# Two-layer hybrid step: attention, convolutions and routed experts on one NeuronCore

A Trainium2 kernel in raw Bass, and a series of changes to it. Each change is traced through the code, then its result is given.

The kernel runs a two-layer network step over 512 prompt tokens and 8 sequences of 4 sample tokens, with attention and convolution mixers followed by 32 routed experts. Each engine runs its own program: SP streams weights and expert rows, PE multiplies and transposes, Activation and DVE evaluate and evacuate PSUM, and Pool adds residuals and issues the indirect DMAs. For the experts, Pool scatters normalised rows into `x_dram`, where each expert owns a block of 64 rows; SP loads the blocks in pairs, and experts with more than 64 rows take extra passes in `further`. Expert outputs are stored to DRAM and gathered back per token through `idx`. Semaphore counts order the producers and consumers, and `meet` joins PE, Activation, DVE and Pool at the phase ends.

## The inputs

The reference program's inputs, by name, type and shape:

~~~text
x_prompt: float32 [1, 512, 1024]
x_sample: float32 [8, 4, 1024]
cache_k: float32 [1, 80, 128, 4, 128]
cache_v: float32 [1, 80, 128, 4, 128]
state_conv_b: float32 [1, 8, 30, 512]
state_conv_c: float32 [1, 8, 2, 1024]
page_table: int32 [8, 8]
c_prompt: float32 [1, 1024]
c_sample: float32 [8, 1024]
norm_mix_g: float32 [2, 1024]
norm_ffn_g: float32 [2, 1024]
w_ada: float32 [2, 1024, 6144]
b_ada: float32 [2, 6144]
w_in_a: float32 [1, 1024, 2560]
q_norm_g: float32 [1, 2, 64]
k_norm_g: float32 [1, 2, 64]
lam_q1: float32 [1, 64]
lam_k1: float32 [1, 64]
lam_q2: float32 [1, 64]
lam_k2: float32 [1, 64]
subln_g: float32 [1, 128]
convb_w: float32 [1, 31, 1, 512]
convb_b: float32 [1, 512]
convb_ln_g: float32 [1, 512]
convb_ln_b: float32 [1, 512]
w_out_a: float32 [1, 1024, 1024]
w_in_c: float32 [1, 1024, 3072]
convc_w: float32 [1, 3, 1, 1024]
w_out_c: float32 [1, 1024, 1024]
w_group: float32 [2, 1024, 4]
b_group: float32 [2, 4]
w_router: float32 [2, 1024, 32]
b_router: float32 [2, 32]
w_gate_up: float32 [2, 32, 1024, 1024]
w_down: float32 [2, 32, 512, 1024]
~~~

## The kernel

This version passes the check below. Parts that the changes do not touch are left out, as marked.

~~~python
from contextlib import ExitStack
import numpy as np
import concourse.bass as bass
from concourse import mybir
F32 = mybir.dt.float32
I32 = mybir.dt.int32
ALU = mybir.AluOpType
ACT = mybir.ActivationFunctionType
AX = mybir.AxisListType.X
P = 128
D = 1024
KD = D // P
TP, NSEQ, TS = 512, 8, 4
NS = NSEQ * TS
T = TP + NS
NT = TP // P + 1
LS = NT - 1
H, HD = 4, 64
PAST, PAGE = 1024, 128
NPG = PAST // PAGE
BW = 31
PAD = BW - 1
E, G, EG = 32, 4, 8
FE = 512
CAP = 64
NB = -(-T // CAP)
PAIRS = E // 2
XTRA = 2 * (2 * T // CAP)
XR = -(-(E + XTRA + NB - 1) * CAP // P) * P
BIG = 1e30
EPS = 1e-6
LAM_INIT = 0.2
NR = E + G
MODS = 6
SLOT = 4096
NSLOT = 6
C_ID, C_ONE, C_UP, C_I32, C_I32M, C_GRPM, C_I32N, C_ROW, C_FAR, C_PASS, C_EPS, C_SEL, NC = (
    np.cumsum([0, P, P, P, E, E, E, NT * E, E, E, NB - 1, 1, 2 * 4 * H]).tolist())
def expert_of(n):
    return EG * (n % G) + n // G
def constants():
    c = np.zeros((P, NC), np.float32)
    p = np.arange(P)
    turn = np.arange(E)
    c[:, C_ID:C_ID + P] = np.eye(P)
    c[:, C_ONE:C_ONE + P] = 1
    c[:, C_UP:C_UP + P] = p[:, None] < p[None, :]
    c[:, C_I32:C_I32 + E] = np.arange(E)
    c[:, C_I32M:C_I32M + E] = np.arange(E) - 99
    c[:, C_GRPM:C_GRPM + E] = np.arange(E) // EG - 99
    tok = p[:, None] + P * np.arange(NT)
    c[:, C_I32N:C_I32N + NT * E] = np.where(tok[:, :, None] < T, expert_of(turn) - 99, -1).reshape(P, -1)
    c[:, C_ROW:C_ROW + E] = CAP * turn
    c[:, C_FAR:C_FAR + E] = E * CAP - CAP - CAP * turn
    c[:, C_PASS:C_PASS + NB - 1] = CAP * np.arange(1, NB)
    c[:, C_EPS] = EPS
    r = np.arange(8 * H)
    for m in range(2):
        c[r, C_SEL + 16 * m + 4 * (r // 8) + r % 4] = (r // 4 % 2) == m
    return c
def slot_numbers():
    return np.tile(np.arange(NB * CAP, dtype=np.float32), (P, 1))
def prompt_bias():
    p, j = np.arange(P)[:, None], np.arange(TP)[None, :]
    dist = p - j + (TP - P)
    return np.stack([np.where(dist >= 0, -2.0 ** (-2 * (h + 1)) * dist, -BIG) for h in range(H)], 1).reshape(
        P, H * TP).astype(np.float32)
def sample_bias():
    r = np.arange(8 * H)
    slope, t = -2.0 ** (-2.0 * (r // 8 + 1)), r % 4
    past = slope[:, None] * (PAST + t[:, None] - np.arange(PAST)[None, :])
    key = np.arange(NS)
    new = []
    for b in range(NSEQ):
        dist = t[:, None] - (key % TS)[None, :]
        new.append(np.where((key[None, :] // TS == b) & (dist >= 0), slope[:, None] * dist, -BIG))
    return np.concatenate([past] + new, 1).astype(np.float32)
W_PRM, W_C, W_LAM = 0, 512, 1536
W_U, W_US, W_CV, W_V, W_RAW, W_SG = 0, 2168, 3256, 5432, 7992, 9528
W_N = W_SG + T
W_PT, W_E = W_RAW, W_CV
W_QB, W_S, W_PS, W_KT, W_QC, W_QN = 2168, 3256, 4312, 7992, 9016, 9144
W_SQ, W_RN = W_CV, W_V
W_VP, W_CG, W_Y3, W_VS, W_VK, W_VN, W_ST, W_SO = 0, 514, 1602, 2146, 2530, 2546, 3072, 4096
W_AP, W_BP, W_AS, W_BS = 0, 1024, 2048, 3072
R_LG, R_ME, R_HOT, R_CC, R_CUM, R_T, R_M2, R_PR, R_MH, R_TH, R_EX = (
    4096, 4280, 4440, 4760, 4920, 5112, 5272, 5432, 5592, 5912, 6168)
W_XG, W_XT, W_HH, W_HT, W_Y = 0, 2048, 4096, 4608, 5120
W_XG2, W_XT2, W_HH2, W_HT2, W_Y2, W_G2 = 6144, 7168, 7680, 7936, 8192, 8704
W_ROW = 2048
W_YB, W_G, W_GS = 2048, 6200, 7224
W_RA, W_RB = 9760, 9400
assert W_RA + KD * NS <= W_N and W_RB + KD * NS <= W_RA and R_EX + 6 * 48 <= W_RB and W_G2 + D <= W_RA
def hybrid_step(nc, a, o):
    with ExitStack() as ctx:
        def sb(name, shape, dt=F32):
            return ctx.enter_context(nc.sbuf_tensor(name, shape, dt))
        def sem(name):
            return ctx.enter_context(nc.semaphore(name))
        ring = sb("ring", [P, NSLOT, SLOT])
        X = sb("X", [P, NT, D])
        Hb = sb("Hb", [P, NT, D])
        hT = sb("hT", [P, KD, T])
        W = sb("W", [P, W_N])
        C = sb("C", [P, NC])
# ... lines 106 to 110 left out
        qkg = sb("qkg", [P, 2, P])
        lamw = sb("lamw", [P, 8])
        cT = sb("cT", [P, KD, 9])
        st = sb("st", [P, 96])
        cmb = sb("cmb", [8 * H, 32])
        pgt = sb("pgt", [1, NSEQ * NPG], I32)
        tab = [sb(f"tab{l}", [1, 2, E], I32) for l in range(2)]
        idx = sb("idx", [P, 2, NT], I32)
        wts = sb("wts", [P, 2, NT])
        late = sb("late", [P, 1])
        ps = ctx.enter_context(nc.psum_tensor("ps", [P, 8, 512], F32))
        x_dram = nc.dram_tensor("x_rows", (XR, D), F32).ap()
        ident, ones, upper = C[:, C_ID:C_ID + P], C[:, C_ONE:C_ONE + P], C[:, C_UP:C_UP + P]
        epsc = C[:, C_EPS:C_EPS + 1]
        bT = prm[:, 0:96]
        gT = prm[:, 96:128].rearrange("p (n c) -> p n c", c=KD)
        cbb, lng, lnb, subg = prm[:, 128:132], prm[:, 132:136], prm[:, 136:140], prm[:, 140:141]
        ccw = prm[:, 141:165].rearrange("p (w c) -> p w c", c=KD)
        cbw = prm[:, 165:289].rearrange("p (w c) -> p w c", c=4)
        neglam = lamw[:, 4:5]
        def w(at, *dims, rows=P):
            v = W[0:rows, at:at + int(np.prod(dims))]
            if len(dims) == 1:
                return v
            n = "abcd"[:len(dims)]
            return v.rearrange(f"p ({' '.join(n)}) -> p {' '.join(n)}", **dict(zip(n, dims)))
        def bank(b, *dims, rows=P, at=0):
            v = ps[0:rows, b, at:at + int(np.prod(dims))]
            if len(dims) == 1:
                return v
            n = "abcd"[:len(dims)]
            return v.rearrange(f"p ({' '.join(n)}) -> p {' '.join(n)}", **dict(zip(n, dims)))
        uT, uS = w(W_U, 4, PAD + TP), w(W_US, 4, NSEQ, PAD + TS)
        cv, V, raw, sg = w(W_CV, 4, T), w(W_V, NT, 512), w(W_RAW, 3, 512), w(W_SG, T)
        hflat = Hb[:, :, :].rearrange("p a b -> p (a b)")
        QT = hflat[:, 0:H * T].rearrange("p (h t) -> p h t", h=H)
        KT = hflat[:, H * T:2 * H * T].rearrange("p (h t) -> p h t", h=H)
# ... lines 148 to 151 left out
        hh, hhT, yh = w(W_HH, 2, 256), w(W_HT, 2, 2, P), w(W_Y, 2, 512)
        xg2, xT2 = w(W_XG2, D, rows=CAP), w(W_XT2, KD, CAP)
        hh2, hhT2, yh2 = w(W_HH2, 256), w(W_HT2, 2, P), w(W_Y2, 512)
        tflat = hT[:, :, :].rearrange("p c t -> p (c t)")
        def y_pair(i, k):
            at = 2 * i + k
            r = P if i < LS else NS
            if i < 2:
                return hflat[0:r, D * at:D * at + D]
            if i < LS:
                return W[0:r, D * (at - 4):D * (at - 4) + D]
            return tflat[0:r, D * (1 + k):D * (2 + k)]
        def y_rows(at):
            return x_dram[at, :].rearrange("s (z c) -> z s c", z=2)
        def rows(i):
            return P if i < LS else NS
        def toks(i):
            return slice(P * i, P * i + rows(i))
        def mod(l, m):
            return modT[:, MODS * KD * l + KD * m:MODS * KD * l + KD * m + KD, :]
        slot_in = [sem(f"slot_in{s}") for s in range(NSLOT)]
        slot_free = [sem(f"slot_free{s}") for s in range(NSLOT)]
        phase_end = sem("phase_end")
        S = {n: sem(n) for n in (
            "params_in x_in page_in stats_set c_silu c_tr c_ev row_ok row_tr prm_tr prm_ev lam_sum lam_exp ada_ev "
            "u_mm u_sig u_ok u_state st_tr st_ev conv un_ok uo_tr uo_ev "
            "tok_mm tok_copy tok_sq tok_ss tok_root tok_n tok_g tok_tr tok_ev kv_out "
            "bias_in at_s at_b at_m at_e at_p at_tr at_pt at_o at_ov "
            "qb_ok sp_q sp_kt sp_eva sp_evd sp_s sp_d sp_e sp_pt sp_ptev sp_ov "
            "on_sq on_mm on_root on_ok ln_mm ln_x ln_sq ln_root ln_n out_dma "
            "bch_mm cg_ok z_ok vs_in vs_tr vs_ok vo_tr vo_ok dve carried rows_set").split()}
        per_layer = dict(rms1_sum=NT, rms1_root=1, rms1_inv=1, rms2_sum=NT, rms2_root=1, xn_a=2, xn_d=3, tr1=KD + 1,
                         ev1a=4, ev1d=5, gate_mm=1, gate_ev=4, wo_mm=2 * NT, wo_mul=2 * NT, wo_add=2 * NT, bc_mm=1,
                         bc_ev=8, rep_ok=4, h_mul=NT, h_ok=NT, disp=32 * NT, tr2=KD + 1, ev2a=4, ev2d=5, lg_mm=1,
                         r_dif=1, r_exp=1, r_ok=1, cnt_mm=1, idx_ok=1, bounds=1, gate2_mm=1,
                         gate2_ev=4, y_w1=NT, y_mul=NT, y_add=NT)
        L = {n: sem(n) for n in per_layer}
        def layer_wait(eng, l, name, n):
            eng.wait_ge(L[name], per_layer[name] * l + n)
        M = {n: sem("m_" + n) for n in "xt_mm xa_ok xd_ok gu_mm silu_ok h_ok ht_mm ht_ok down_mm y_ok".split()}
        x_in, y_out = ([sem(f"{n}{j}") for j in range(2)] for n in ("x_rows_in", "y_rows_out"))
        y_in = [sem(f"y_pair_in{i}") for i in range(NT)]
        F = {n: sem("f_" + n) for n in "gathered products act dve stored".split()}
        AHEAD = 2
        seq = 16 * NPG
        in0 = [80 + 4 * seq] * 4 + [96, 80]
        in1 = [in0[s] + 16 * PAIRS + (32 if s < 2 else 16) for s in range(NSLOT)]
        base_in = [in0, in1]
        def linker(eng, name):
            n = [0]
            def link(ins):
                n[0] += 1
                ins.then_inc(S[name], 1)
                eng.wait_ge(S[name], n[0])
            return link
        def meet(eng, k):
            eng.drain().then_inc(phase_end, 1)
            eng.wait_ge(phase_end, 4 * (k + 1))
        def done(l, n):
            return n + (E * l + AHEAD + 1)
        def pdone(l, p):
            return p + (PAIRS * l + AHEAD + 1)
        def further(eng, l, e, one_pass):
            passes = eng.value_load(tab[l][0:1, 0, bass.ds(e, 1)], min_val=1, max_val=NB)
            with eng.If(passes > 1):
                before = eng.value_load(tab[l][0:1, 1, bass.ds(e, 1)], min_val=0, max_val=XTRA - 1)
                with eng.Fori(1, NB) as b:
                    with eng.If(passes > b):
                        one_pass(before + b)
                    eng.nop()
                eng.nop()
            eng.nop()
        def each_expert(eng, step):
            step(0, 0, 0, 0, first=True)
            with eng.Fori(0, 7) as q:
                step(4 * q + 1, 1, 2 * q, 0, nxt=(1, q, 2 * q + 1))
                step(4 * q + 2, 0, 2 * q + 1, 1)
                step(4 * q + 3, 1, 2 * q + 1, 1, nxt=(0, q + 1, 2 * q + 2))
                step(4 * q + 4, 0, 2 * q + 2, 0)
            step(E - 3, 1, 14, 0, nxt=(1, 7, 15))
            step(E - 2, 0, 15, 1)
            step(E - 1, 1, 15, 1)
        def carry(eng):
            eng.sem_inc(S["carried"], 1)
        block = ctx.enter_context(nc.Block())
        @block.sync
        def _(sp):
            def load(s, src):
                sp.dma_start(ring[:, s, :].rearrange("p (k n) -> p k n", k=KD), src).then_inc(slot_in[s], 16)
            ada = a["w_ada"].rearrange("l (k p) n -> l p k n", p=P)
            with sp.Fori(0, 2) as l:
                with sp.Fori(0, 2) as h:
                    for s in range(NSLOT):
                        sp.wait_ge(slot_free[s], 2 * l + h + 1)
# ... lines 246 to 257 left out
            sp.wait_ge(S["tok_mm"], 2 * NT)
            with sp.Fori(0, 4) as it:
                for s in range(4):
                    sp.wait_ge(S["page_in"], 16)
# ... lines 262 to 269 left out
            def experts(l):
                gu = a["w_gate_up"][l].rearrange("e (k p) n -> e p k n", p=P)
                dn = a["w_down"][l].rearrange("e (k p) n -> e p k n", p=P)
                def part(e, j, k):
                    src = gu[e, :, 4 * k:4 * k + 4, :] if k < 2 else dn[e, :, :, :]
                    sp.dma_start(ring[:, 3 * j + k, :].rearrange("p (k n) -> p k n", k=4), src).then_inc(
                        slot_in[3 * j + k], 16)
# ... lines 277 to 286 left out
                def rows_in(p, j):
                    sp.wait_ge(M["xt_mm"], pdone(l, p - 2))
                    sp.dma_start(xg[:, j, :], x_dram[bass.ds(P * p, P), :]).then_inc(x_in[j], 16)
                def rows_out(n, j):
                    sp.wait_ge(M["y_ok"], done(l, n))
                    sp.dma_start(y_rows(bass.ds(CAP * n, CAP)), yh[:, j, :]).then_inc(y_out[j], 16)
                def step(n, j, e, first=False, pair=None):
                    sp.wait_ge(M["ht_mm"], done(l, n))
                    part(e, j, 0)
                    part(e, j, 1)
                    if pair is not None:
                        rows_in(*pair)
                    if not first:
                        rows_out(n - 1, 1 - j)
                    sp.wait_ge(M["down_mm"], done(l, n))
                    part(e, j, 2)
                layer_wait(sp, l, "disp", 32 * NT)
# ... lines 304 to 306 left out
                def quad(q, last=False):
                    step(4 * q + 1, 1, 3 * EG + q)
                    step(4 * q + 2, 0, q + 1, pair=(2 * q + 3, 1))
                    step(4 * q + 3, 1, EG + q + 1)
                    step(4 * q + 4, 0, 2 * EG + q + 1, pair=None if last else (2 * q + 4, 0))
# ... lines 312 to 317 left out
                rows_out(E - 1, 1)
                sp.wait_ge(M["down_mm"], done(l, E - 1))
            experts(0)
            winc = a["w_in_c"][0].rearrange("(k p) n -> p k n", p=P)
# ... lines 322 to 330 left out
        def _(pe):
            mm, tr = nc.tensor.matmul, nc.tensor.transpose
            def tile8(s):
                return ring[:, s, :].rearrange("p (k n) -> p k n", k=KD)
# ... lines 335 to 345 left out
            def row_turns(it, s):
                n = NSLOT * it + s
                pe.wait_ge(S["row_ok"], n + 1)
                pe.wait_ge(S["ada_ev"], n + 1)
                carry(pe)
                for m in range(4):
                    x = tr(ps[:, 2 + s % 2, 9 * m:9 * m + 9], w(W_ROW, 2, 4, P, rows=9)[:, s % 2, m, :], ident[0:9, 0:9])
                x.then_inc(S["row_tr"], 1)
# ... lines 354 to 382 left out
            def spread(l, n, src, b0, at=W_RA):
                for c in range(KD):
                    mm(ps[:, b0 + c // 4, P * (c % 4):P * (c % 4) + P], src[:, c, 0:1].to_broadcast([P, P]), ident,
                       start=True, stop=True)
                layer_wait(pe, l, "rep_ok", n)
                for c in range(KD):
                    x = mm(ps[0:NS, b0 + 2 + c // 4, P * (c % 4):P * (c % 4) + P], w(at, KD, NS)[:, c, :], ident,
                           start=True, stop=True)
                return x
# ... lines 392 to 462 left out
            def scores(u):
                h, i = divmod(u, 4)
                if u >= 2:
                    pe.wait_ge(S["at_b"], 2 * (u - 1))
                for m in range(2):
                    x = mm(ps[:, 2 * (u % 2) + m, 0:P * (i + 1)], QT[HD * m:HD * m + HD, h, P * i:P * i + P],
                           KT[HD * m:HD * m + HD, h, 0:P * (i + 1)], start=True, stop=True)
                x.then_inc(S["at_s"], 1)
# ... lines 471 to 492 left out
            def key_turns(sk, q):
                for g in range(4):
                    at = 512 * (4 * (q // 4) + g) + P * (q % 4)
                    x = tr(ps[:, 3 + q % 2, P * g:P * g + P], ring[:, sk, at:at + P], ident)
                x.then_inc(S["sp_kt"], 1)
# ... lines 498 to 541 left out
            def ffn(l, k0):
                spread(l, 2, scT[:, 2 + l, :, :], 0)
                spread(l, 3, mod(l, 3), 4, W_RB).then_inc(L["bc_mm"], 1)
                layer_wait(pe, l, "bc_ev", 8)
                layer_wait(pe, l, "h_ok", NT)
                for c in range(KD):
                    if c >= 4:
# ... lines 549 to 569 left out
                def gate_up(xt, j, signal):
                    for k in range(KD):
                        at = ring[:, 3 * j + k // 4, D * (k % 4):D * (k % 4) + D].rearrange("p (g f) -> p g f", g=2)
                        for z in range(2):
                            x = mm(ps[CAP * z:CAP * z + CAP, 2 + j, :], xt[:, k, :], at[:, :, 256 * z:256 * z + 256],
                                   start=(k == 0), stop=(k == KD - 1))
                    x.then_inc(signal, 1)
                def h_turns(src, j, signal):
                    for k in range(2):
                        x = tr(ps[:, 4 + 3 * j, P * k:P * k + P], src[:, P * k:P * k + P], ident)
                    x.then_inc(signal, 1)
                def down(ht, j, signal):
                    for k in range(FE // P):
                        for z in range(2):
                            at = D * k + 512 * z
                            x = mm(ps[CAP * z:CAP * z + CAP, 5 + j, :], ht[:, k % 2, CAP * (k // 2):CAP * (k // 2) + CAP],
                                   ring[:, 3 * j + 2, at:at + 512], start=(k == 0), stop=(k == FE // P - 1))
                    x.then_inc(signal, 1)
                def pair_turns(lane, count, p):
                    pe.wait_ge(x_in[lane], count * 16 + (16 * (PAIRS // 2) * l + 16))
                    pe.wait_ge(M["xa_ok"], pdone(l, p - 1))
                    pe.wait_ge(M["xd_ok"], pdone(l, p - 1))
                    carry(pe)
                    for k in range(KD):
                        x = tr(ps[:, k // 4, P * (k % 4):P * (k % 4) + P], xg[:, lane, P * k:P * k + P], ident)
                    x.then_inc(M["xt_mm"], 1)
                def last_product(n, j, p):
                    pe.wait_ge(M["ht_ok"], done(l, n))
                    pe.wait_ge(slot_in[3 * j + 2], p * 16 + (base_in[l][3 * j + 2] + 16))
                    pe.wait_ge(M["y_ok"], done(l, n - 2))
                    carry(pe)
                    down(hhT[:, j], j, M["down_mm"])
                def step(n, j, p, lane, first=False, nxt=None):
                    pe.wait_ge(slot_in[3 * j], p * 16 + (base_in[l][3 * j] + 16))
                    pe.wait_ge(slot_in[3 * j + 1], p * 16 + (base_in[l][3 * j + 1] + 16))
                    pe.wait_ge(M["xa_ok"], pdone(l, p))
                    pe.wait_ge(M["xd_ok"], pdone(l, p))
                    pe.wait_ge(M["h_ok"], done(l, n - 2))
                    carry(pe)
                    gate_up(xT[:, lane, :, CAP * j:CAP * j + CAP], j, M["gu_mm"])
                    turned = p
                    if nxt is not None:
                        pair_turns(*nxt)
                        turned = nxt[2]
                    def one_pass(c):
                        pe.wait_ge(F["gathered"], c * 16)
                        pe.wait_ge(M["xa_ok"], pdone(l, turned))
                        carry(pe)
                        for k in range(KD):
                            x = tr(ps[:, 0, CAP * k:CAP * k + CAP], xg2[:, P * k:P * k + P], ident[0:CAP, 0:CAP])
                        x.then_inc(F["products"], 1)
                        pe.wait_ge(F["act"], c * 2 - 1)
                        pe.wait_ge(M["h_ok"], done(l, n))
                        gate_up(xT2, j, F["products"])
                        pe.wait_ge(F["dve"], c * 3 - 2)
                        pe.wait_ge(M["ht_ok"], done(l, n - 2))
                        h_turns(hh2, j, F["products"])
                        pe.wait_ge(F["dve"], c * 3 - 1)
                        pe.wait_ge(slot_in[3 * j + 2], p * 16 + (base_in[l][3 * j + 2] + 16))
                        pe.wait_ge(M["y_ok"], done(l, n - 2))
                        down(hhT2, j, F["products"])
                        pe.wait_ge(F["dve"], c * 3)
                        pe.wait_ge(F["act"], c * 2)
                    further(pe, l, n, one_pass)
                    if not first:
                        last_product(n - 1, 1 - j, p - 1 + j)
                    pe.wait_ge(M["h_ok"], done(l, n))
                    pe.wait_ge(M["ht_ok"], done(l, n - 2))
                    carry(pe)
                    h_turns(hh[:, j, :], j, M["ht_mm"])
                pair_turns(0, 0, 0)
                each_expert(pe, step)
# ... lines 642 to 677 left out
        def _(act):
            fn = nc.scalar.activation
            def copy(out, src, **k):
                return fn(out, src, ACT.Copy, **k)
            def ld(dst, src):
                act.dma_start(dst, src).then_inc(S["params_in"], 16)
# ... lines 684 to 703 left out
            for q, n in enumerate(("lam_q1", "lam_k1", "lam_q2", "lam_k2")):
                ld(w(W_LAM, 4, HD)[:, q, :], a[n].to_broadcast([P, HD]))
            for l in range(2):
                ld(rb[:, l, 0:G], a["b_group"][l:l + 1, :].to_broadcast([P, G]))
                ld(rb[:, l, G:NR], a["b_router"][l:l + 1, :].to_broadcast([P, E]))
                ld(wr[:, l, :, 0:G], a["w_group"][l].rearrange("(k p) n -> p k n", p=P))
                ld(wr[:, l, :, G:NR], a["w_router"][l].rearrange("(k p) n -> p k n", p=P))
# ... lines 711 to 715 left out
            fn(lamw[:, 2:4], lamw[:, 0:2], ACT.Exp).then_inc(S["lam_exp"], 1)
            with act.Fori(0, 4) as it:
                for s in range(NSLOT):
                    n = NSLOT * it + s
# ... lines 720 to 722 left out
            def root(out, src, n):
                return fn(out, src, ACT.Sqrt, scale=1.0 / n, bias=epsc[0:src.shape[0], :])
            def rms(l, r):
                for i in range(NT):
                    fn(Hb[0:rows(i), i, :], X[0:rows(i), i, :], ACT.Square,
                       accum_out=st[0:rows(i), i:i + 1]).then_inc(L[f"rms{r}_sum"], 1)
                layer_wait(act, l, f"rms{r}_sum", NT)
                root(st[:, 8:8 + NT], st[:, 0:NT], D).then_inc(L[f"rms{r}_root"], 1)
            def norm(l):
                rms(l, 1)
                layer_wait(act, l, "rms1_inv", 1)
                for i in range(2):
                    fn(Hb[:, i, :], X[:, i, :], ACT.Copy, scale=st[:, 16 + i:17 + i]).then_inc(L["xn_a"], 1)
            def norm_ev(l):
                for c in range(0, KD, 2):
                    layer_wait(act, l, "tr1", c + 1)
                    fn(hT[:, c, 0:TP], ps[:, c % 4, :], ACT.Identity, scale=scT[:, l, c, 0:1],
                       bias=mod(l, 0)[:, c, 0:1]).then_inc(L["ev1a"], 1)
            def gates(l, name, to=w(W_G, D), to_s=w(W_GS, D, rows=NS)):
                layer_wait(act, l, name + "_mm", 1)
                for z in range(2):
                    copy(to[:, 512 * z:512 * z + 512], ps[:, 4 + z, :]).then_inc(L[name + "_ev"], 1)
                    copy(to_s[:, 512 * z:512 * z + 512], ps[0:NS, 6 + z, :]).then_inc(L[name + "_ev"], 1)
            act.wait_ge(S["x_in"], 32)
            act.wait_ge(S["stats_set"], 1)
            norm(0)
            meet(act, 0)
            act.dma_start(x_dram.rearrange("(n p) d -> p n d", p=P), X[:, 0:1, :].to_broadcast([P, XR // P, D])).then_inc(
                S["rows_set"], 16)
            for r in range(2):
                act.dma_start(w(W_CV + 512 * r, 512, rows=120),
                              a["state_conv_b"][0, 4 * r:4 * r + 4].rearrange("s t c -> (s t) c")).then_inc(S["u_state"], 16)
            norm_ev(0)
            for m in range(4):
                act.wait_ge(S["u_mm"], m + 1)
                if m >= 1:
                    act.wait_ge(S["u_ok"], 2 * m)
                fn(sg[:, 0:TP], ps[:, 2 * (m % 2) + 1, :], ACT.Sigmoid).then_inc(S["u_sig"], 1)
                fn(sg[:, TP:T], ps[:, 4 + m % 2, NS:2 * NS], ACT.Sigmoid).then_inc(S["u_sig"], 1)
            def tok_ev(v):
                i, r = v % NT, rows(v % NT)
                act.wait_ge(S["tok_tr"], v + 1)
                fn((QT if v < NT else KT)[:, :, toks(i)], bank(6 + v % 2, H, P)[:, :, 0:r], ACT.Copy,
                   scale=HD ** -0.5 if v < NT else 1.0).then_inc(S["tok_ev"], 1)
# ... lines 767 to 811 left out
            meet(act, 2)
            act.dma_start(w(0, H * TP), a["prompt_bias"]).then_inc(S["bias_in"], 16)
            e = w(W_E, 4, TP)
            def exps(u):
                n = P * (u % 4 + 1)
                act.wait_ge(S["at_m"], u + 1)
                for m in range(2):
                    fn(e[:, 2 * (u % 2) + m, 0:n], e[:, 2 * (u % 2) + m, 0:n], ACT.Exp, bias=st[:, 4 * (u % 2) + 2 + m:4 * (u % 2) + 3 + m],
                       accum_out=st[:, 8 + 2 * (u % 2) + m:9 + 2 * (u % 2) + m]).then_inc(S["at_e"], 1)
# ... lines 821 to 832 left out
            meet(act, 3)
            act.dma_start(w(0, PAST + NSEQ * NS, rows=32), a["sample_bias"]).then_inc(S["bias_in"], 16)
            with act.Fori(0, 4) as it:
                for b in range(2):
# ... lines 837 to 860 left out
            def ffn(l, k0):
                rms(l, 2)
                layer_wait(act, l, "bc_mm", 1)
                for n, at in enumerate((W_AP, W_AS, W_BP, W_BS)):
                    r = NS if n % 2 else P
                    for z in range(2):
                        copy(w(at + 512 * z, 512, rows=r), ps[0:r, 2 * n + z, :]).then_inc(L["bc_ev"], 1)
                for c in range(0, KD, 2):
                    layer_wait(act, l, "tr2", c + 1)
                    copy(hT[:, c, 0:TP], ps[:, c % 4, :]).then_inc(L["ev2a"], 1)
                layer_wait(act, l, "r_dif", 1)
                fn(st[:, 56:76], st[:, 56:76], ACT.Exp)
                fn(st[:, 76:81], st[:, 76:81], ACT.Exp).then_inc(L["r_exp"], 1)
                meet(act, k0)
                gates(l, "gate2", w(W_G2, D), tflat[0:NS, 0:D])
                def flat(x):
                    return x.rearrange("p a b -> p (a b)")
                def pair_turned(lane, count, p):
                    act.wait_ge(M["xt_mm"], pdone(l, p))
                    act.wait_ge(M["gu_mm"], done(l, 2 * p - 3))
                    carry(act)
                    copy(flat(xT[:, lane, 0:4, :]), ps[:, 0, :]).then_inc(M["xa_ok"], 1)
                def product_out(n, j, p):
                    act.wait_ge(M["down_mm"], done(l, n))
                    if not (isinstance(p, int) and p + PAIRS * l == 0):
                        act.wait_ge(y_out[j], p * 16 + 16 * PAIRS * l)
                    carry(act)
                    copy(yh[:, j, :], ps[:, 5 + j, :]).then_inc(M["y_ok"], 1)
                def step(n, j, p, lane, first=False, nxt=None):
                    act.wait_ge(M["gu_mm"], done(l, n))
                    act.wait_ge(M["ht_mm"], done(l, n - 2))
                    carry(act)
                    fn(hh[:, j, :], ps[:, 2 + j, 0:256], ACT.Silu).then_inc(M["silu_ok"], 1)
                    if nxt is not None:
                        pair_turned(*nxt)
                    def one_pass(c):
                        act.wait_ge(F["products"], c * 4 - 3)
                        copy(flat(xT2), ps[:, 0, :]).then_inc(F["act"], 1)
                        act.wait_ge(F["products"], c * 4 - 2)
                        fn(hh2, ps[:, 2 + j, 0:256], ACT.Silu).then_inc(F["act"], 1)
                    further(act, l, n, one_pass)
                    if not first:
                        product_out(n - 1, 1 - j, p - 1 + j)
                pair_turned(0, 0, 0)
                each_expert(act, step)
                product_out(E - 1, 1, PAIRS - 1)
                meet(act, k0 + 1)
                for i in range(NT):
                    act.wait_ge(y_in[i], 32 * (l + 1))
                    ya = y_pair(i, 0)
                    fn(ya, ya, ACT.Copy, scale=wts[0:rows(i), 0, i:i + 1]).then_inc(L["y_w1"], 1)
# ... lines 912 to 942 left out
        def _(dve):
# ... lines 944 to 946 left out
            def b3(x, n):
                return x.unsqueeze(len(x.shape)).to_broadcast(list(x.shape) + [n])
# ... lines 949 to 965 left out
            def norm(l):
                layer_wait(dve, l, "rms1_root", 1)
                v.reciprocal(st[:, 16:16 + NT], st[:, 8:8 + NT]).then_inc(L["rms1_inv"], 1)
                layer_wait(dve, l, "rms1_inv", 1)
                for i in range(2, NT):
                    ts(Hb[0:rows(i), i, :], X[0:rows(i), i, :], st[0:rows(i), 16 + i:17 + i], None,
                       ALU.mult).then_inc(L["xn_d"], 1)
# ... lines 973 to 984 left out
            def norm_ev(l):
                for c in range(1, KD, 2):
                    layer_wait(dve, l, "tr1", c + 1)
                    ts(hT[:, c, 0:TP], ps[:, c % 4, :], scT[:, l, c, 0:1], mod(l, 0)[:, c, 0:1], ALU.mult,
                       ALU.add).then_inc(L["ev1d"], 1)
                layer_wait(dve, l, "tr1", KD + 1)
                hs = hT[:, :, TP:T].rearrange("p c (s t) -> p c s t", t=TS)
                link(tt(hs, bank(4, KD, NSEQ, TS), b3(scT[:, l, :, 1:9], TS), ALU.mult))
                tt(hs, hs, b3(mod(l, 0)[:, :, 1:9], TS), ALU.add).then_inc(L["ev1d"], 1)
# ... lines 994 to 1005 left out
            def conv_tap(n):
                k, c = divmod(n, 4)
                if n >= 4:
                    dve.wait_ge(S["conv"], n - 3)
                if k == 0:
                    x = ts(cv[:, c, 0:TP], uT[:, c, 0:TP], cbw[:, 0, c:c + 1], cbb[:, c:c + 1], ALU.mult, ALU.add)
                else:
                    x = stt(out=cv[:, c, 0:TP], in0=uT[:, c, k:k + TP], scalar=cbw[:, k, c:c + 1], in1=cv[:, c, 0:TP],
                            op0=ALU.mult, op1=ALU.add)
                x.then_inc(S["conv"], 1)
# ... lines 1016 to 1049 left out
            def maxima(u):
# ... lines 1051 to 1059 left out
                dve.wait_ge(S["at_b"], 2 * u + 2)
                ts(st[:, s + 2:s + 4], st[:, s:s + 2], -1.0, None, ALU.mult).then_inc(S["at_m"], 1)
            maxima(0)
            for u in range(4 * H):
# ... lines 1064 to 1085 left out
            with dve.Fori(0, 4) as it:
                for b in range(2):
# ... lines 1088 to 1108 left out
                    dve.wait_ge(S["sp_d"], 8 * n + 13)
                    ts(st[0:32, 5:6], st[0:32, 4:5], -1.0, None, ALU.mult).then_inc(S["sp_d"], 1)
                    dve.wait_ge(S["sp_e"], n + 1)
                    v.reciprocal(st[0:32, 7:8], st[0:32, 6:7]).then_inc(S["sp_d"], 1)
                    dve.wait_ge(S["sp_d"], 8 * n + 15)
                    ts(cmb[:, 16:32], cmb[:, 0:16], st[0:32, 7:8], None, ALU.mult).then_inc(S["sp_d"], 1)
                    dve.wait_ge(slot_free[2 * b + 1], it + 6)
                    v.tensor_copy(hT[:, 0:H, bass.ds(n * TS + TP, TS)], bank(6, H, TS)).then_inc(S["sp_ov"], 1)
# ... lines 1117 to 1124 left out
            def repeat(src, at=W_RA):
                v.tensor_copy(w(at, KD, NSEQ, TS), b3(src[:, :, 1:9], TS)).then_inc(L["rep_ok"], 1)
            def out_mul(l):
                repeat(mod(l, 2))
                layer_wait(dve, l, "gate_ev", 4)
                for u in range(2 * NT):
                    z, i = divmod(u, NT)
                    layer_wait(dve, l, "wo_mm", u + 1)
                    if u >= 2:
                        layer_wait(dve, l, "wo_add", u - 1)
                    tt(w(W_YB, 2, 512, rows=rows(i))[:, u % 2, :], ps[0:rows(i), u % 4, :],
                       w((W_G if i < LS else W_GS) + 512 * z, 512, rows=rows(i)), ALU.mult).then_inc(L["wo_mul"], 1)
            out_mul(0)
            meet(dve, 6)
            def ffn(l, k0):
# ... lines 1140 to 1224 left out
                def flat(x):
                    return x.rearrange("p a b -> p (a b)")
                def pair_turned(lane, count, p):
                    dve.wait_ge(M["xt_mm"], pdone(l, p))
                    dve.wait_ge(M["gu_mm"], done(l, 2 * p - 3))
                    carry(dve)
                    v.tensor_copy(flat(xT[:, lane, 4:8, :]), ps[:, 1, :]).then_inc(M["xd_ok"], 1)
                def step(n, j, p, lane, first=False, nxt=None):
                    dve.wait_ge(M["silu_ok"], done(l, n))
                    tt(hh[:, j, :], hh[:, j, :], ps[:, 2 + j, 256:512], ALU.mult).then_inc(M["h_ok"], 1)
                    if nxt is not None:
                        pair_turned(*nxt)
                    def one_pass(c):
                        dve.wait_ge(F["act"], c * 2)
                        tt(hh2, hh2, ps[:, 2 + j, 256:512], ALU.mult).then_inc(F["dve"], 1)
                        dve.wait_ge(F["products"], c * 4 - 1)
                        v.tensor_copy(flat(hhT2), ps[:, 4 + 3 * j, 0:256]).then_inc(F["dve"], 1)
                        dve.wait_ge(F["products"], c * 4)
                        v.tensor_copy(yh2, ps[:, 5 + j, :]).then_inc(F["dve"], 1)
                    further(dve, l, n, one_pass)
                    dve.wait_ge(M["ht_mm"], done(l, n))
                    dve.wait_ge(M["down_mm"], done(l, n - 2))
                    carry(dve)
                    v.tensor_copy(flat(hhT[:, j]), ps[:, 4 + 3 * j, 0:256]).then_inc(M["ht_ok"], 1)
                pair_turned(0, 0, 0)
                each_expert(dve, step)
# ... lines 1251 to 1266 left out
            for c in range(KD):
# ... lines 1268 to 1275 left out
                link(ts(y3[:, 0:TP], vp[:, 0:TP], ccw[:, 0, c:c + 1], None, ALU.mult))
                link(ts(y3s, vS[:, c, :, 0:TS], ccw[:, 0, c:c + 1], None, ALU.mult))
                for k in (1, 2):
                    link(stt(out=y3[:, 0:TP], in0=vp[:, k:k + TP], scalar=ccw[:, k, c:c + 1], in1=y3[:, 0:TP],
# ... lines 1280 to 1289 left out
        def _(pool):
            g = nc.gpsimd
            meet(pool, 0)
            for u in range(2 * NT):
                i, r = u % NT, rows(u % NT)
                pool.wait_ge(S["tok_n"], u + 1)
                rv = raw[0:r, u % 3, :].rearrange("p (h d) -> p h d", h=H)
                g.tensor_tensor(rv, rv, qkg[0:r, u // NT:u // NT + 1, :].to_broadcast([r, H, P]), ALU.mult).then_inc(
                    S["tok_g"], 1)
                if u >= NT:
# ... lines 1300 to 1308 left out
                       else o["v_sample"][0].rearrange("s t h d -> (s t) (h d)"))
                pool.dma_start(dst, V[0:rows(i), i, :]).then_inc(S["kv_out"], 16)
            pool.wait_ge(S["kv_out"], 32 * NT)
            for k in range(1, 6):
                meet(pool, k)
            def out_add(l):
                for u in range(2 * NT):
                    z, i = divmod(u, NT)
                    layer_wait(pool, l, "wo_mul", u + 1)
                    xv = X[0:rows(i), i, 512 * z:512 * z + 512]
                    g.tensor_tensor(xv, xv, w(W_YB, 2, 512, rows=rows(i))[:, u % 2, :], ALU.add).then_inc(
                        L["wo_add"], 1)
            pool.wait_ge(S["rows_set"], 16)
            out_add(0)
            meet(pool, 6)
            def ffn(l, k0):
                layer_wait(pool, l, "bc_ev", 8)
                for i in range(NT):
                    layer_wait(pool, l, "h_mul", i + 1)
                    hv = Hb[0:rows(i), i, :]
                    g.tensor_tensor(hv, hv, w(W_BP if i < LS else W_BS, D, rows=rows(i)), ALU.add).then_inc(
                        L["h_ok"], 1)
                layer_wait(pool, l, "h_ok", NT)
                layer_wait(pool, l, "idx_ok", 1)
                for i in range(NT):
                    for k in range(2):
                        g.indirect_dma_start(out=x_dram, out_offset=bass.IndirectOffsetOnAxis(
                            ap=idx[0:rows(i), k, i:i + 1], axis=0), in_=Hb[0:rows(i), i, :], in_offset=None,
                            bounds_check=XR - 1, oob_is_err=False).then_inc(L["disp"], 16)
                layer_wait(pool, l, "disp", 32 * NT)
                layer_wait(pool, l, "bounds", 1)
                meet(pool, k0)
                def step(n, j, p, lane, first=False, nxt=None):
                    def one_pass(c):
                        at = bass.ds(c * CAP + (E - 1) * CAP, CAP)
                        pool.dma_start(xg2, x_dram[at, :]).then_inc(F["gathered"], 16)
                        pool.wait_ge(F["dve"], c * 3)
                        carry(pool)
                        pool.dma_start(y_rows(at), yh2).then_inc(F["stored"], 16)
                        pool.wait_ge(F["stored"], c * 16)
                        carry(pool)
                    further(pool, l, n, one_pass)
                each_expert(pool, step)
                for j in range(2):
                    pool.wait_ge(y_out[j], 16 * PAIRS * (l + 1))
                meet(pool, k0 + 1)
                for i in range(NT):
                    for k in range(2):
                        g.indirect_dma_start(out=y_pair(i, k), out_offset=None, in_=x_dram,
                                             in_offset=bass.IndirectOffsetOnAxis(ap=idx[0:rows(i), k, i:i + 1], axis=0),
                                             bounds_check=XR - 1, oob_is_err=False).then_inc(y_in[i], 16)
                for i in range(NT):
                    layer_wait(pool, l, "y_mul", i + 1)
                    xv = X[0:rows(i), i, :]
                    g.tensor_tensor(xv, xv, y_pair(i, 0), ALU.add).then_inc(L["y_add"], 1)
            ffn(0, 7)
            meet(pool, 9)
            meet(pool, 10)
            out_add(1)
            meet(pool, 11)
            ffn(1, 12)
_INS = ["x_prompt", "x_sample", "cache_k", "cache_v", "state_conv_b", "state_conv_c", "page_table", "c_prompt",
        "c_sample", "norm_mix_g", "norm_ffn_g", "w_ada", "b_ada", "w_in_a", "q_norm_g", "k_norm_g", "lam_q1", "lam_k1",
        "lam_q2", "lam_k2", "subln_g", "convb_w", "convb_b", "convb_ln_g", "convb_ln_b", "w_out_a", "w_in_c", "convc_w",
        "w_out_c", "w_group", "b_group", "w_router", "b_router", "w_gate_up", "w_down"]
_OUTS = [("y_prompt", (1, TP, D)), ("y_sample", (NSEQ, TS, D)), ("k_prompt", (1, 1, TP, H, P)),
         ("v_prompt", (1, 1, TP, H, P)), ("k_sample", (1, NSEQ, TS, H, P)), ("v_sample", (1, NSEQ, TS, H, P)),
         ("conv_b_prompt", (1, 1, PAD, 512)), ("conv_b_sample", (1, NSEQ, PAD, 512)),
         ("conv_c_prompt", (1, 1, 2, D)), ("conv_c_sample", (1, NSEQ, 2, D))]
def kernel(**inputs):
    import concourse.bacc as _bacc
    from concourse.bass_utils import run_bass_kernel_spmd as _run
    nc = _bacc.Bacc("TRN2", target_bir_lowering=False, num_devices=1)
    arrays, a = {}, {}
    given = {n: inputs[n] for n in _INS}
    given.update(consts=constants(), prompt_bias=prompt_bias(), sample_bias=sample_bias(), slot_numbers=slot_numbers())
    for name, x in given.items():
        x = np.ascontiguousarray(x)
        arrays[f"in_{name}_dram"] = x
        a[name] = nc.dram_tensor(f"in_{name}_dram", x.shape, mybir.dt.from_np(x.dtype), kind="ExternalInput").ap()
    o = {name: nc.dram_tensor(f"out_{name}_dram", shape, F32, kind="ExternalOutput").ap() for name, shape in _OUTS}
    hybrid_step(nc, a, o)
    r = _run(nc, [arrays], core_ids=[0])
    return tuple(r.results[0][f"out_{name}_dram"] for name, _ in _OUTS)
~~~

## The check

Each version is built for the chip and then run in the instruction-level simulator with its race detector on. The run must end, and the outputs must be finite and agree with the reference within bounds. A version can fail by a data race (a PSUM bank conflict among them), a semaphore race, a deadlock, NaN or inf, wrong values, a read of memory that it has not written, or a refusal by the build. The simulator fills memory that was never written with NaN and refuses most reads of bytes that still belong to an earlier tile.

## Change 1, to the kernel above

~~~diff
--- before.py
+++ after.py
@@ -58,8 +58,6 @@
     for m in range(2):
         c[r, C_SEL + 16 * m + 4 * (r // 8) + r % 4] = (r // 4 % 2) == m
     return c
-def slot_numbers():
-    return np.tile(np.arange(NB * CAP, dtype=np.float32), (P, 1))
 def prompt_bias():
     p, j = np.arange(P)[:, None], np.arange(TP)[None, :]
     dist = p - j + (TP - P)
@@ -120,6 +118,7 @@
         late = sb("late", [P, 1])
         ps = ctx.enter_context(nc.psum_tensor("ps", [P, 8, 512], F32))
         x_dram = nc.dram_tensor("x_rows", (XR, D), F32).ap()
+        y_dram = nc.dram_tensor("y_rows", (XR, D), F32).ap()
         ident, ones, upper = C[:, C_ID:C_ID + P], C[:, C_ONE:C_ONE + P], C[:, C_UP:C_UP + P]
         epsc = C[:, C_EPS:C_EPS + 1]
         bT = prm[:, 0:96]
@@ -162,7 +161,7 @@
                 return W[0:r, D * (at - 4):D * (at - 4) + D]
             return tflat[0:r, D * (1 + k):D * (2 + k)]
         def y_rows(at):
-            return x_dram[at, :].rearrange("s (z c) -> z s c", z=2)
+            return y_dram[at, :].rearrange("s (z c) -> z s c", z=2)
         def rows(i):
             return P if i < LS else NS
         def toks(i):
@@ -614,7 +613,6 @@
                     def one_pass(c):
                         pe.wait_ge(F["gathered"], c * 16)
                         pe.wait_ge(M["xa_ok"], pdone(l, turned))
-                        carry(pe)
                         for k in range(KD):
                             x = tr(ps[:, 0, CAP * k:CAP * k + CAP], xg2[:, P * k:P * k + P], ident[0:CAP, 0:CAP])
                         x.then_inc(F["products"], 1)
@@ -1318,7 +1316,6 @@
                     xv = X[0:rows(i), i, 512 * z:512 * z + 512]
                     g.tensor_tensor(xv, xv, w(W_YB, 2, 512, rows=rows(i))[:, u % 2, :], ALU.add).then_inc(
                         L["wo_add"], 1)
-            pool.wait_ge(S["rows_set"], 16)
             out_add(0)
             meet(pool, 6)
             def ffn(l, k0):
@@ -1354,7 +1351,7 @@
                 meet(pool, k0 + 1)
                 for i in range(NT):
                     for k in range(2):
-                        g.indirect_dma_start(out=y_pair(i, k), out_offset=None, in_=x_dram,
+                        g.indirect_dma_start(out=y_pair(i, k), out_offset=None, in_=y_dram,
                                              in_offset=bass.IndirectOffsetOnAxis(ap=idx[0:rows(i), k, i:i + 1], axis=0),
                                              bounds_check=XR - 1, oob_is_err=False).then_inc(y_in[i], 16)
                 for i in range(NT):
@@ -1381,7 +1378,7 @@
     nc = _bacc.Bacc("TRN2", target_bir_lowering=False, num_devices=1)
     arrays, a = {}, {}
     given = {n: inputs[n] for n in _INS}
-    given.update(consts=constants(), prompt_bias=prompt_bias(), sample_bias=sample_bias(), slot_numbers=slot_numbers())
+    given.update(consts=constants(), prompt_bias=prompt_bias(), sample_bias=sample_bias())
     for name, x in given.items():
         x = np.ascontiguousarray(x)
         arrays[f"in_{name}_dram"] = x
~~~

The change moves expert outputs into a new `y_dram` that the final gather reads, and removes `slot_numbers`, the `carry(pe)` in `one_pass` and Pool's wait on `rows_set`. Two things are to be checked: whether the fill DMA has finished with `X` and `x_dram` before `out_add(0)` and the scatter write them, and whether every `y_dram` row named by `idx` is written before it is gathered.

The fill is an Activation-queue DMA whose two sides have 128 as slowest dimension; the later `prompt_bias` load into `w(0, H * TP)` does too. By the Trainium skill's page "DMA: Bandwidth & Descriptors", each uses 16 engines, and an engine's completion increment lands only after its earlier writes, so this load's completion covers the fill. The `sample_bias` load overwrites `W[0:32, 0:1280]`, part of the same bytes. A shared queue does not order the two, and the kernel above is free of races, so the first is complete when Activation issues the second. `meet(pool, 5)` needs 24 arrivals, and Activation's sixth follows that issue. Pool's `out_add(0)` and scatter come after it.

`rows_out` stores 32 blocks of 64 rows; `one_pass` stores the rest at `at`. `y_rows` and the gather keep their row numbers and both move to `y_dram`, so each row named by `idx` still receives its expert's output. Pool waits for `y_out[j]` at 256 per layer and for `F["stored"]` after each pass, then gathers. PE's waits on `gathered` and `xa_ok` remain without `carry(pe)`.

Verdict: it passes the check.

Result: the version passed the check.

## Change 2, to the kernel above

~~~diff
--- before.py
+++ after.py
@@ -1318,7 +1318,6 @@
                     xv = X[0:rows(i), i, 512 * z:512 * z + 512]
                     g.tensor_tensor(xv, xv, w(W_YB, 2, 512, rows=rows(i))[:, u % 2, :], ALU.add).then_inc(
                         L["wo_add"], 1)
-            pool.wait_ge(S["rows_set"], 16)
             out_add(0)
             meet(pool, 6)
             def ffn(l, k0):
~~~

The change removes Pool's wait for `rows_set` to reach 16 ahead of `out_add(0)`. Two things are to be checked: whether the fill DMA's read of `X[:, 0:1, :]` is complete before `out_add(0)` writes `X`, and whether its write of `x_dram` is complete before the indirect DMAs counted by `disp` write rows there.

The fill is issued on Activation's queue after `meet(act, 0)`, with 128 as the slowest dimension of both sides. The Trainium skill's page "DMA: Bandwidth & Descriptors" gives such a copy 16 engines, and lets an engine's semaphore increment land only after that engine's earlier writes. The `prompt_bias` load follows on the same queue, also with 128 partitions, so its completion covers the fill on every engine, the reads of `X[:, 0:1, :]` included. The `sample_bias` load then writes `W[0:32, 0:1280]`, inside `w(0, H * TP)`. Queue order does not separate the two loads, and the kernel above has no race, so the first is complete when Activation issues the second. That issue precedes Activation's sixth arrival, and `meet(pool, 5)` waits for 24. The fill's read is over before `out_add(0)`.

The scatter is ten indirect DMAs in `ffn(0, 7)`, 160 counts of `disp`. Pool issues them after `out_add(0)` and `meet(pool, 6)`, hence after the same 24 arrivals. The fill's write to `x_dram` has landed by then, and rows the scatter leaves alone keep finite data.

Verdict: it passes the check.

Result: the version passed the check.

## Change 3, to the kernel above

~~~diff
--- before.py
+++ after.py
@@ -188,7 +188,7 @@
         L = {n: sem(n) for n in per_layer}
         def layer_wait(eng, l, name, n):
             eng.wait_ge(L[name], per_layer[name] * l + n)
-        M = {n: sem("m_" + n) for n in "xt_mm xa_ok xd_ok gu_mm silu_ok h_ok ht_mm ht_ok down_mm y_ok".split()}
+        M = {n: sem("m_" + n) for n in "xt_mm xa_ok xd_ok g0_mm gu_mm silu_ok h_ok ht_mm ht_ok down_mm y_ok".split()}
         x_in, y_out = ([sem(f"{n}{j}") for j in range(2)] for n in ("x_rows_in", "y_rows_out"))
         y_in = [sem(f"y_pair_in{i}") for i in range(NT)]
         F = {n: sem("f_" + n) for n in "gathered products act dve stored".split()}
@@ -215,9 +215,15 @@
             passes = eng.value_load(tab[l][0:1, 0, bass.ds(e, 1)], min_val=1, max_val=NB)
             with eng.If(passes > 1):
                 before = eng.value_load(tab[l][0:1, 1, bass.ds(e, 1)], min_val=0, max_val=XTRA - 1)
-                with eng.Fori(1, NB) as b:
-                    with eng.If(passes > b):
-                        one_pass(before + b)
+                one_pass(before + 1)
+                with eng.If(passes > 2):
+                    one_pass(before + 2)
+                    with eng.If(passes > 3):
+                        with eng.Fori(3, NB) as b:
+                            with eng.If(passes > b):
+                                one_pass(before + b)
+                            eng.nop()
+                        eng.nop()
                     eng.nop()
                 eng.nop()
             eng.nop()
~~~

The change adds a semaphore `g0_mm` to `M` and rewrites `further` so that passes 1 and 2 are written out under nested `If` blocks and `Fori` starts at 3. Two things are to be checked: whether every engine runs `one_pass` exactly once, in order, for each pass from 1 to `passes - 1`, and whether `passes` and `before` hold their values throughout the nested blocks.

`NB` is 9, so the replaced `eng.Fori(1, NB)` ran b = 1 to 8 and called `one_pass(before + b)` where `passes > b`. The new code calls pass 1 under `passes > 1`, pass 2 under `passes > 2`, and under `passes > 3` loops b = 3 to 8 with the same guard. For `passes` 1, 3 and 9 that gives none, two and eight calls, ascending. PE, Activation, DVE and Pool all call `further` with the same expert and read the same `tab[l]`. Each pass raises `products` by 4, `act` by 2, `dve` by 3 and `gathered` by 16, matching waits up to `c * 4`, `c * 2`, `c * 3` and `c * 16`. Every c runs once on each engine.

`passes` and `before` come from two `value_load` calls made ahead of the first pass. The four `one_pass` bodies contain waits, increments, DMAs and compute; none assigns either value, and `b` belongs to the inner `Fori`. Both therefore hold through the nested blocks. `g0_mm` brings the printed semaphores from 149 to 150, and the diff adds neither an increment nor a wait on it.

Verdict: it passes the check.

Result: the version passed the check.

## Change 4, on top of change 1

~~~diff
--- before.py
+++ after.py
@@ -26,7 +26,7 @@
 NB = -(-T // CAP)
 PAIRS = E // 2
 XTRA = 2 * (2 * T // CAP)
-XR = -(-(E + XTRA + NB - 1) * CAP // P) * P
+XR = E * CAP + (XTRA + NB - 1) * CAP
 BIG = 1e30
 EPS = 1e-6
 LAM_INIT = 0.2
@@ -745,8 +745,6 @@
             act.wait_ge(S["stats_set"], 1)
             norm(0)
             meet(act, 0)
-            act.dma_start(x_dram.rearrange("(n p) d -> p n d", p=P), X[:, 0:1, :].to_broadcast([P, XR // P, D])).then_inc(
-                S["rows_set"], 16)
             for r in range(2):
                 act.dma_start(w(W_CV + 512 * r, 512, rows=120),
                               a["state_conv_b"][0, 4 * r:4 * r + 4].rearrange("s t c -> (s t) c")).then_inc(S["u_state"], 16)
~~~

The change computes `XR` without rounding up to a multiple of `P` and removes the Activation-queue DMA that fills `x_dram` from `X`. Two things are to be checked: whether `XR` covers every row that `rows_in`, `one_pass` and the indirect DMAs address, and whether every `x_dram` row loaded into `xg` or `xg2` has been written beforehand.

`E` is 32, `XTRA` is 34 and `NB - 1` is 8, so the old expression rounds 74 * 64 = 4736 up to a multiple of 128. Since 4736 is 37 * 128, rounding adds nothing, and the new expression, 2048 + 42 * 64, is 4736 too. `rows_in` reaches row 2047. `one_pass` reaches c = 33 + 8 = 41, ending at row 4671, and the indirect DMAs are bounded by `XR - 1`. The size holds.

In the version it starts from, `y_rows` addresses `y_dram`, so `x_dram` was written by the fill and by Pool's scatter. Without the fill, layer 0's scatter alone precedes the loads: for each of 5 tiles and 2 choices it writes `rows(i)` rows, 2 * (4 * 128 + 32) = 1088 at most. SP passes the wait on `disp` at 160 and loads `x_dram[bass.ds(P * p, P), :]` into `xg`; PE's `pair_turns` consumes p = 0 to 15, hence 2048 rows. At least 960 of them were never written and hold NaN in the simulator. The first load that includes such a row brings NaN out of `x_dram`.

Verdict: it produces NaN or inf.

Result: the version produced NaN or inf.

~~~text
NonfiniteError: x_rows has 114688 nan elements, 87.5%
~~~
